# A change to a kernel

A Trainium2 kernel in Tile for eight cores. Each change is traced through the code before it is run; then its result is given, and at the end why.

## The inputs

From the reference program:

~~~python
D_MODEL = 1024
BATCH = 1
SEQ = 256
DEPTH = 1
CHUNK = 64
Q_BLOCK = 128
POOL_WINDOWS = (2, 4, 8, 16)
N_POOL_GROUPS = len(POOL_WINDOWS)
POOL_WIDTH = D_MODEL // 2
POOL_GROUP = POOL_WIDTH // N_POOL_GROUPS
N_HEADS = 4
HEAD_DIM = D_MODEL // 16
V_HEAD_DIM = 2 * HEAD_DIM
QK_WIDTH = N_HEADS * 2 * HEAD_DIM
ATTN_WIDTH = N_HEADS * V_HEAD_DIM
ROT_DIM = HEAD_DIM // 4
ROPE_THETA = 500000.0
N_BRANCHES = 2
IN_WIDTH = POOL_WIDTH + 2 * QK_WIDTH + ATTN_WIDTH + N_BRANCHES * D_MODEL
N_EXPERTS = 32
TOP_K = 4
D_EXPERT = D_MODEL
SWIGLU_LIMIT = 7.0
SWIGLU_ALPHA = 1.702
NORM_EPS = 1e-6
kernel_name = "hybrid_pool_diffattn_moe_block"
_drawn_inputs = setup_float32
def setup_float32(seed: int = 0) -> dict:
    key = jax.random.key(0)
    ks = jax.random.split(key, 26)
    f32 = jnp.float32
    nrm = lambda k, shape, sc: jax.random.normal(k, shape, f32) * sc
    L, D, E, F = DEPTH, D_MODEL, N_EXPERTS, D_EXPERT
    return {
        "x": nrm(ks[0], (BATCH, SEQ, D), 1.0),
        "mix_norm_g": 1.0 + nrm(ks[1], (L, D), 0.05),
        "w_in": nrm(ks[2], (L, D, IN_WIDTH), D ** -0.5),
        "b_branch_gate": nrm(ks[3], (L, N_BRANCHES * D), 0.02),
        "pool_w": nrm(ks[4], (L, N_POOL_GROUPS, POOL_GROUP, POOL_GROUP), POOL_GROUP ** -0.5),
        "pool_scale": 1.0 + nrm(ks[5], (L, POOL_WIDTH), 0.1),
        "pool_up": nrm(ks[6], (L, POOL_WIDTH, D), POOL_WIDTH ** -0.5),
        "q_norm_g": 1.0 + nrm(ks[7], (L, HEAD_DIM), 0.05),
        "k_norm_g": 1.0 + nrm(ks[8], (L, HEAD_DIM), 0.05),
        "lambda_q1": nrm(ks[9], (L, HEAD_DIM), 0.1),
        "lambda_k1": nrm(ks[10], (L, HEAD_DIM), 0.1),
        "lambda_q2": nrm(ks[11], (L, HEAD_DIM), 0.1),
        "lambda_k2": nrm(ks[12], (L, HEAD_DIM), 0.1),
        "subln_g": 1.0 + nrm(ks[13], (L, V_HEAD_DIM), 0.05),
        "attn_up": nrm(ks[14], (L, ATTN_WIDTH, D), ATTN_WIDTH ** -0.5),
        "w_out": nrm(ks[15], (L, D, D), D ** -0.5),
        "ffn_norm_g": 1.0 + nrm(ks[16], (L, D), 0.05),
        "router_w": nrm(ks[17], (L, D, E), D ** -0.5),
        "router_b": nrm(ks[18], (L, E), 0.01),
        "exp_w_gate": nrm(ks[19], (L, E, D, F), D ** -0.5),
        "exp_b_gate": nrm(ks[20], (L, E, F), 0.02),
        "exp_w_up": nrm(ks[21], (L, E, D, F), D ** -0.5),
        "exp_b_up": nrm(ks[22], (L, E, F), 0.02),
        "exp_w_down": nrm(ks[23], (L, E, F, D), F ** -0.5),
        "exp_b_down": nrm(ks[24], (L, E, D), 0.02),
    }
def setup_float32(seed=0):
    import zlib
    import numpy as np
    out = dict(_drawn_inputs(seed))
    spreads = {}
    factors = {'b_branch_gate': 3.16,
     'lambda_k1': 5.419,
     'exp_b_gate': 7.054,
     'exp_b_up': 8.0,
     'exp_b_down': 6.691}
    for name, (base, spread) in spreads.items():
        noise = np.random.default_rng([zlib.crc32(name.encode()), seed]).standard_normal(out[name].shape)
        drawn = base * np.exp(spread * noise) if base else spread * noise
        out[name] = __import__('jax').numpy.asarray(drawn.astype(out[name].dtype))
    for name, factor in factors.items():
        out[name] = (out[name] * factor).astype(out[name].dtype)
    return out
def setup_inputs():
    return {k: jnp.asarray(v).astype(jnp.bfloat16) for k, v in setup_float32(0).items()}
~~~

## The kernel

This version passes the check below. Parts that the changes do not touch are left out, as marked.

~~~python
import numpy as np
import ml_dtypes
import concourse.bass as bass
from concourse import mybir
from concourse.kernels.custom_comms.operand import get_peer_info
from concourse.libnrt import PhysicalAddress, logical_to_physical_core_id
BF = mybir.dt.bfloat16
F32 = mybir.dt.float32
ALU = mybir.AluOpType
ACTF = mybir.ActivationFunctionType
AX = mybir.AxisListType
ALL8 = ("core_a", "core_b", "hbm")
NE = 4
CAP = 64
ARMS = 512
THR = 64
EPS = 1e-6
DEPTH = 1 << 20
EARLY = 3 << 18
SHALLOW = ()
BLOCKS = ((0, 512), (512, 768), (768, 1024))
def input_shard_spec():
    return {
        "w_out": (None, ALL8[:2], None),
        "pool_up": (None, None, ALL8[:2]),
        "attn_up": (None, None, ALL8[:2]),
        "exp_w_gate": (None, ALL8, None, None),
        "exp_b_gate": (None, ALL8, None),
        "exp_w_up": (None, ALL8, None, None),
        "exp_b_up": (None, ALL8, None),
        "exp_w_down": (None, ALL8, None, None),
        "exp_b_down": (None, ALL8, None),
    }
def _tables():
    bf = ml_dtypes.bfloat16
    core = np.zeros((8, 128, 352), np.float32)
# ... lines 37 to 75 left out
    for j in range(4):
        msk[j, 384 + 32 * j:416 + 32 * j] = 1.0
    return core.astype(bf), com, msk.astype(bf)
def kernel(tc, ins, outs):
    nc = tc.nc
# ... lines 81 to 88 left out
    with ExitStack() as st:
        cp = st.enter_context(tc.sbuf_pool(name="const", bufs=1))
        rp = st.enter_context(tc.sbuf_pool(name="recv", bufs=1))
        wp = st.enter_context(tc.sbuf_pool(name="wts", bufs=1))
        pp = st.enter_context(tc.psum_pool(name="ps", bufs=1))
        def bank(i, shape, dt=F32, name="pb"):
            return pp.tile(shape, dt, name=f"{name}", tag=f"bank{i}")
        every = rp.tile([128, 8, 128], BF, name="every")
        big = rp.tile([128, 2048], BF, name="big")
        rs1 = rp.tile([128, 2, 1024], BF, name="rs1")
        H2 = rp.tile([128, 4, 2, 256], BF, name="H2")
        comb4 = rp.tile([128, 2, 4], F32, name="comb4")
# ... lines 101 to 104 left out
        rs2 += [rp.tile([128, 2, hi - lo], BF, name=f"rs2_{lo}")[:] for lo, hi in blocks[1:]]
        outg += [rp.tile([128, (hi - lo) // 128, 256], BF, name=f"outg_{lo}")[:] for lo, hi in blocks[1:]]
# ... lines 107 to 110 left out
        sems2 = [(cc.sems[5 + 2 * b], cc.sems[6 + 2 * b]) for b in range(len(blocks))]
        def send(sem, n, m, key, pieces):
            for arm in tc.SwitchCoreId([mybir.EngineType.Pool], n=ARMS):
                me = arm.logical % 8
                groups = {}
                for t in range(me - me % n, me - me % n + n):
                    to = PhysicalAddress.from_phys(
                        logical_to_physical_core_id(arm.logical - me + t, node_id_4=arm.node_id_4, trn_type="TRN2"),
                        node_id=arm.node_id_4)
                    reach = get_peer_info(arm.pa, to).peer_dma_mask if to != arm.pa else 0xFFFF
                    groups.setdefault((reach.bit_count(), key(t), reach), []).append(to)
                used, moves = 0, []
                for (_, k, reach), tos in sorted(groups.items(), key=lambda g: g[0]):
                    free = [e for e in range(16) if (reach & ~used) >> e & 1][:m]
                    assert len(free) == m
# ... lines 126 to 131 left out
        ones = cp.tile([128, 128], BF, name="ones")
        nc.vector.memset(ones[:], 1.0)
        half_c = cp.tile([128, 8], F32, name="half_c")
        nc.vector.memset(half_c[:], -0.5)
        epsc = cp.tile([128, 1], F32, name="epsc")
        nc.vector.memset(epsc[:], EPS)
        tl = cp.tile([128, 1], F32, name="tl")
        nc.scalar.activation(tl[:], epsc[:], ACTF.Sqrt)
        xt = cp.tile([128, 2, 1024], BF, name="xt", tag="A4", bufs=1)
        xr = ins["x"][0].rearrange("(h p) d -> p h d", p=128)
        nc.sync.dma_start(out=xt[:, 0, :], in_=xr[:, 0, :])
        comf = cp.tile([128, 144], F32, name="comf")
# ... lines 144 to 146 left out
        rows = cp.tile([28, 128], BF, name="rows")
# ... lines 148 to 150 left out
        rw = cp.tile([128, 4, 2, 32], BF, name="rw")
        nc.scalar.dma_start(out=rw[:].rearrange("p c j e -> p c (j e)"),
                          in_=ins["router_w"][0].rearrange("(c i j) e -> i c (j e)", c=4, j=2))
        rowg = cp.tile([3, 64], BF, name="rowg")
        rowb = cp.tile([8, 128], BF, name="rowb")
        nc.vector.memset(rowb[:], 0.0)
        ident = com[:, 0:128]
        onesf = cp.tile([128, 128], F32, name="onesf")
        nc.vector.memset(onesf[:], 1.0)
        ebias = cp.tile([128, 2, NE, 128], BF, name="ebias")
        bd = cp.tile([128, 1024], BF, name="bd")
# ... lines 162 to 164 left out
        wx = cp.tile([128, 8, 256], BF, name="wx", tag="q4", bufs=3)
        nc.sync.dma_start(out=wx[:], in_=w_in[:, :, bass.ds((pid % 4) * 512 + (pid // 4) * 256, 256)])
        core = cp.tile([128, 352], BF, name="core")
        nc.sync.dma_start(out=core[:], in_=t_core[bass.ds(pid, 1), :, :].rearrange("o p f -> p (o f)"))
        wg = cp.tile([128, 8, 256], BF, name="wg", tag="q4", bufs=3)
        nc.sync.dma_start(out=wg[:], in_=w_in[:, :, bass.ds((pid % 2) * 1024 + (pid // 2) * 256 + 2048, 256)])
        cf = comf[:, 96:144]
        msk = cp.tile([4, 512], BF, name="msk")
# ... lines 173 to 179 left out
        pw = cp.tile([128, 128], BF, name="pw")
        nc.sync.dma_start(out=pw[:], in_=ins["pool_w"][0, bass.ds(pid // 2, 1)].rearrange("o c d -> c (o d)"))
        up = cp.tile([128, 4, 256], BF, name="up")
# ... lines 183 to 187 left out
        wo = cp.tile([128, 2, 1024], BF, name="wo", tag="q4", bufs=3)
        nc.sync.dma_start(out=wo[:], in_=ins["w_out"][0].rearrange("(k p) d -> p k d", p=128))
        hG = [wp.tile([128, 1, 1024], BF, name=f"hG{i}", tag=f"hG{i}", bufs=1) for i in range(2)]
# ... lines 191 to 194 left out
        def load(key, shape, src):
            t = wp.tile(shape, BF, name="w_%s_%d_%d_%d" % key, tag="w", bufs=54)
            d = nc.sync.dma_start(out=t[:], in_=src)
            dmas.append((d.ins, shape[1] * shape[2] * 256))
            total = 0
            for prev, size in reversed(dmas):
                total += size
                if total > (EARLY if len(dmas) in SHALLOW else DEPTH):
                    tc.add_manual_dep(d.ins, prev.name, mybir.DependencyInfo(
                        mybir.DependencyClass.Sync, mybir.DependencyReason.DATA), reason="weight queue depth")
                    break
            wtiles[key] = t
        for e in range(NE):
# ... lines 208 to 212 left out
            if e < NE - 1:
                for q in range(8):
                    load(("d", e, q, 0), [128, 1, 1024], src[:, q:q + 1, :])
            else:
                for b, (lo, hi) in enumerate(blocks):
                    cuts = range(0, 9, 1024 // (hi - lo))
                    for f0, f1 in zip(cuts, cuts[1:]):
                        key = ("d", e, f0, 1000 + lo)
                        load(key, [128, f1 - f0, hi - lo], src[:, f0:f1, lo:hi])
                        for f in range(f0, f1):
                            wlast[lo, f] = wtiles[key][:, f - f0, :]
        def wdown(e, f, lo):
            if e < NE - 1:
                return wtiles["d", e, f, 0][:, 0, :], 0
            return wlast[lo, f], lo
        def after(d, e):
            tc.add_manual_dep(d.ins, e.ins.name, mybir.DependencyInfo(
                mybir.DependencyClass.NoSync, mybir.DependencyReason.DATA), reason="order")
            return d
        def after_h(d):
            return after(d, hd)
        def warm(n, d, b=7):
            pd = bank(b, [128, 256], name="pd")
            for _ in range(n):
                last = nc.tensor.matmul(pd[:], ones[:], core[:, 0:256], start=True, stop=True)
                if d is not None:
                    after(last, d)
            return last
        pd0 = bank(7, [128, 128], name="pd0")
        for _ in range(22):
            nc.tensor.matmul(pd0[:], ones[:], ones[:], start=True, stop=True)
        junk = cp.tile([128, 1024], BF, name="junk")
        ss1 = cp.tile([128, 2], F32, name="ss1")
        r1 = cp.tile([128, 2], F32, name="r1")
        def rsqrt_of(dst, ss, n, scale):
            nc.vector.tensor_scalar(dst, ss, scale, EPS, ALU.mult, ALU.add)
            return nc.gpsimd.tensor_tensor(dst, dst, half_c[0:dst.shape[0], 0:n], ALU.pow)
        colsT = cp.tile([128, 11], F32, name="colsT")
        gm1 = cp.tile([128, 8], F32, name="gm1")
        pc = bank(6, [128, 28], BF, name="pc")
        nc.tensor.transpose(pc[:], rows[:], ident[0:28, 0:28])
        nc.vector.tensor_scalar(gm1[:], pc[:, 0:8], -1.0, None, ALU.add)
        half_f = cp.tile([128, 8], F32, name="half_f")
        nc.vector.tensor_copy(half_f[:, 0:2], core[:, 256:258])
        nc.vector.tensor_copy(half_f[:, 2:8], core[:, 269:275])
        hT = [cp.tile([128, 2, 256], BF, name=f"hT{i}", tag=f"hx{i}", bufs=1) for i in range(4)]
        for a in range(8):
# ... lines 260 to 262 left out
            hd = nc.vector.tensor_copy(hT[a // 2][:, a % 2, :], pt[:])
            hs = nc.scalar.activation(hG[a // 2][:, a % 2, :], pt[:], ACTF.Copy, scale=gm1[:, a:a + 1])
        s3 = cp.tile([3, 128], BF, name="s3")
        nc.vector.tensor_copy(s3[:], core[0:3, 275:276].to_broadcast([3, 128]))
# ... lines 267 to 271 left out
        cm = cp.tile([128, 2, 24], F32, name="cm")
        cf16 = cf[:, 0:32].rearrange("p (h k) -> p h k", h=2)
        nc.vector.tensor_scalar(cm[:, :, 0:8], cf16[:, :, 0:8], half_f[:, 2:3], half_f[:, 3:4], ALU.mult, ALU.add)
        nc.vector.tensor_scalar(cm[:, :, 8:16], cf16[:, :, 8:16], half_f[:, 2:3], None, ALU.mult)
        nc.vector.tensor_scalar(cm[:, :, 16:24], cf[:, 32:48].rearrange("p (h k) -> p h k", h=2), half_f[:, 2:3],
                                None, ALU.mult)
        G = cp.tile([128, 2, 4, 64], F32, name="G", tag="t2", bufs=5)
        SN = cp.tile([128, 2, 4, 16], F32, name="SN")
# ... lines 280 to 288 left out
        for h in range(2):
            after(nc.scalar.activation(junk[:], xt[:, h, :], ACTF.Square, accum_out=ss1[:, h:h + 1]), hs)
        nc.scalar.activation(r1[:], ss1[:], ACTF.Sqrt, bias=epsc[:], scale=1.0 / 1024)
        pow1 = nc.vector.reciprocal(r1[:], r1[:])
        r1q = cp.tile([128, 2], F32, name="r1q")
        nc.vector.tensor_tensor(r1q[:], r1[:], r1[:], ALU.mult)
        nc.vector.tensor_scalar(r1q[:], r1q[:], 1.0 / 64, None, ALU.mult)
        diag = cp.tile([128, 2, 128], F32, name="diag", tag="diag", bufs=1)
        for h in range(2):
            nc.vector.tensor_scalar(diag[:, h, :], ident, r1[:, h:h + 1], None, ALU.mult)
        r1x = cp.tile([128, 2, 2], F32, name="r1x")
# ... lines 300 to 308 left out
        isel = cp.tile([128, 2, 128], BF, name="isel")
        for h in range(2):
            nc.vector.tensor_scalar(isel[:, h, :], ident, half_f[:, h:h + 1], None, ALU.mult)
        uind = cp.tile([4, 128], BF, name="uind")
        after_h(nc.vector.tensor_scalar(uind[:], msk[:, 0:128], half_f[0:4, 7:8], None, ALU.mult))
        qT = cp.tile([128, 2, 128], BF, name="qT")
        nc.vector.memset(qT[:], 0.0)
        sq = cp.tile([128, 8, 64], F32, name="sq", tag="t2", bufs=5)
        qk4 = prj[:].rearrange("p h (j d) -> p (h j) d", d=64)
        nc.scalar.activation(sq[:], qk4, ACTF.Square)
        ssq = cp.tile([128, 8], F32, name="ssq")
        qn = cp.tile([128, 8, 64], F32, name="qn", tag="t2", bufs=5)
        qr = cp.tile([128, 2, 2, 2, 64], BF, name="qr", tag="qr", bufs=1)
        rt = cp.tile([128, 8, 16], F32, name="rt")
# ... lines 323 to 325 left out
        for h in range(2):
            nc.vector.tensor_scalar(ssq[:, 4 * h:4 * h + 4], ssq[:, 4 * h:4 * h + 4], r1q[:, h:h + 1], EPS, ALU.mult, ALU.add)
        nc.scalar.activation(ssq[:], ssq[:], ACTF.Sqrt)
        nc.vector.reciprocal(ssq[:], ssq[:])
        nc.vector.tensor_tensor(rt[:, :, 0:8], qk4[:, :, 8:16], S8[:, :, 0:8], ALU.mult)
        nc.vector.tensor_tensor(rt[:, :, 8:16], qk4[:, :, 0:8], S8[:, :, 8:16], ALU.mult)
        nc.vector.tensor_tensor(qn[:], qk4, G8, ALU.mult)
        nc.vector.tensor_tensor(qn[:, :, 0:16], qn[:, :, 0:16], rt[:], ALU.add)
        for h in range(2):
            nc.vector.tensor_scalar(ssq[:, 4 * h:4 * h + 4], ssq[:, 4 * h:4 * h + 4], r1x[:, h, 0:1], r1x[:, h, 1:2],
                                    ALU.mult, ALU.add)
        qnj = qn[:].rearrange("p (h j m) d -> p j h m d", h=2, j=2)
        ssj = ssq[:].rearrange("p (h j m) -> p j h m", h=2, j=2)
        for j in range(2):
            sv = nc.vector.tensor_tensor(qr[:, j], qnj[:, j],
                                         ssj[:, j].unsqueeze(3).to_broadcast([128, 2, 2, 64]), ALU.mult)
        send(S_Q, 4, 8, lambda t: t % 4 // 2, lambda me, k: [(qr[:, k].rearrange("p h m d -> p (h m d)"),
                                                       rcv[:, me % 4].rearrange("p h d -> p (h d)"))])
        colsB = cp.tile([128, 8], F32, name="colsB")
# ... lines 345 to 347 left out
        lp = cp.tile([64, 2], F32, name="lp")
# ... lines 349 to 351 left out
        s0 = cp.tile([8, 128], BF, name="s0")
# ... lines 353 to 355 left out
        gsub = cp.tile([128, 128], F32, name="gsub")
        after(nc.scalar.mul(gsub[:], pgs[:], 0.8), sv)
        cnt_i = cp.tile([128, 192], mybir.dt.int32, name="cnt_i", tag="ex0", bufs=1)
        after(nc.gpsimd.iota(cnt_i[:, 0:128], pattern=[[1, 128]], base=0, channel_multiplier=-1), last_row)
        nc.gpsimd.iota(cnt_i[:, 128:192], pattern=[[1, 64]], base=1, channel_multiplier=0)
        Lst = cp.tile([128, 128], BF, name="Lst")
        after(nc.vector.tensor_scalar(Lst[:], cnt_i[:, 0:128], 0.0, None, ALU.is_gt), sv)
        count = cp.tile([128, 64], F32, name="count")
        after(nc.vector.tensor_copy(count[:], cnt_i[:, 128:192]), sv)
        iota = count[:]
        if THR < CAP:
            first = cp.tile([128, 64], F32, name="first")
# ... lines 368 to 370 left out
        le = cp.tile([128, 2], F32, name="le")
        after(nc.scalar.activation(le[:], pls[:], ACTF.Exp), sv)
        lam = cp.tile([128, 1], F32, name="lam")
        nc.vector.tensor_scalar(lam[:], le[:, 1:2], le[:, 0:1], -0.2, ALU.subtract, ALU.add)
        prb = bank(5, [128, 256], name="prb")
        nc.tensor.matmul(prb[:], onesf[:], diag[:].rearrange("p h t -> p (h t)"), start=True, stop=True)
        rB = cp.tile([128, 256], F32, name="rB", tag="rB", bufs=1)
# ... lines 378 to 387 left out
        kT = cp.tile([128, 256], BF, name="kT")
# ... lines 389 to 400 left out
        pT = cp.tile([128, 128], BF, name="pT")
# ... lines 402 to 404 left out
        mine = cp.tile([128, 2, 128], BF, name="mine")
        nc.scalar.activation(mine[:, 0, :], pyg[:], ACTF.Copy, scale=colsT[:, 10:11])
        mx = cp.tile([128, 2], F32, name="mx")
        nc.vector.reduce_max(mx[:], psc[:], AX.X)
        nmx = cp.tile([128, 2], F32, name="nmx")
        nc.vector.tensor_scalar(nmx[:], mx[:], -0.125, None, ALU.mult)
        ex = cp.tile([128, 2, 256], BF, name="ex", tag="t1", bufs=1)
        sm = cp.tile([128, 2], F32, name="sm")
        eT = cp.tile([128, 2, 256], BF, name="eT", tag="qr", bufs=1)
        po = bank(6, [128, 2, 128], name="po")
        for m in range(2):
            nc.scalar.activation(ex[:, m, :], psc[:, m, :], ACTF.Exp, bias=nmx[:, m:m + 1], scale=0.125,
                                 accum_out=sm[:, m:m + 1])
        for m in range(2):
# ... lines 419 to 426 left out
        rs = cp.tile([128, 2], F32, name="rs")
        nc.vector.reciprocal(rs[:], sm[:])
        nc.vector.tensor_tensor(rs[:, 1:2], rs[:, 1:2], lam[:], ALU.mult)
        o1 = cp.tile([128, 128], F32, name="o1")
        nc.vector.tensor_scalar(o1[:], po[:, 0, :], rs[:, 0:1], None, ALU.mult)
        nc.vector.scalar_tensor_tensor(o1[:], po[:, 1, :], rs[:, 1:2], o1[:], ALU.mult, ALU.add)
        so = cp.tile([128, 1], F32, name="so")
        nc.scalar.activation(junk[:, 0:128], o1[:], ACTF.Square, accum_out=so[:])
        rsqrt_of(so[:], so[:], 1, 1.0 / 128)
        ob = cp.tile([128, 128], BF, name="ob")
# ... lines 437 to 440 left out
        mo = nc.vector.tensor_copy(mine[:, 1, :], poT[:])
        send(S_O, 8, 4, lambda t: t % 2, lambda me, k: [(mine[:, k], every[:, me])])
        rb = cp.tile([1, 32], BF, name="rb")
        after(nc.gpsimd.dma_start(out=rb[:], in_=ins["router_b"][:, :]), pow1)
        g2r = cp.tile([4, 256], BF, name="g2r")
        after(nc.gpsimd.dma_start(out=g2r[:], in_=ins["ffn_norm_g"][0].rearrange("(c f) -> c f", c=4)), pow1)
        after(nc.gpsimd.dma_start(out=ebias[0:8, 0], in_=ins["exp_b_gate"][0].rearrange("e (a p) -> a e p", p=128)), pow1)
        after(nc.gpsimd.dma_start(out=ebias[0:8, 1], in_=ins["exp_b_up"][0].rearrange("e (a p) -> a e p", p=128)), pow1)
        after(nc.gpsimd.dma_start(out=bd[0:NE, :], in_=ins["exp_b_down"][0]), pow1)
        blk = cp.tile([128, 8, 64], BF, name="blk")
# ... lines 451 to 457 left out
        th = cp.tile([128, 2, 256], F32, name="th", tag="t2", bufs=5)
        after(nc.vector.tensor_tensor(th[:], pg[:], rB[:].unsqueeze(1).to_broadcast([128, 2, 256]), ALU.mult), sv)
        for s in range(2):
            nc.scalar.activation(th[:, s, :], th[:, s, :], ACTF.Tanh, bias=colsT[:, 8 + s:9 + s], scale=0.5)
        px2 = bank(0, [128, 256], name="px2")
        def own_rows(src, first):
            for q in range(4):
                for h in range(2):
                    lhs = core[:, 288 + 32 * h:320 + 32 * h] if first else com[:, 128 + 32 * h:160 + 32 * h]
                    d = nc.tensor.matmul(px2[32 * q:32 * q + 32, :], lhs, src[:, h, 256 * q:256 * q + 256],
                                         start=first and h == 0, stop=not first and h == 1, skip_group_check=True)
            return d
        pre = own_rows(xt, True)
        pg2 = bank(1, [128, 256], name="pg2")
        pre = after(nc.tensor.matmul(pg2[:], msk[:, 384:512], g2r[:], start=True, stop=True), pre)
        g2b = cp.tile([128, 256], F32, name="g2b", tag="diag", bufs=1)
        after(nc.scalar.copy(g2b[:], pg2[:]), mo)
        sumq = cp.tile([128, 4, 32], F32, name="sumq")
# ... lines 476 to 480 left out
        mT = cp.tile([128, 2, 256], BF, name="mT")
        for k in range(2):
            py = bank(3 - k, [128, 256], name=f"py{k}")
            for g in range(4):
                after(nc.tensor.matmul(py[:], up[:, g, 128 * k:128 * k + 128], ev[:, 256 * g:256 * g + 256],
                                       start=g == 0, stop=g == 3), pre)
            nc.vector.scalar_tensor_tensor(mT[:, k, :], th[:, k, :], 1.0, py[:], ALU.add, ALU.mult)
        part = cp.tile([128, 2, 1024], BF, name="part", tag="B4", bufs=1)
        pxs = [bank(4 + i, [128, 512], name=f"px{i}") for i in range(4)]
# ... lines 490 to 494 left out
        for i in range(4):
            h, n = divmod(i, 2)
            if n == 0:
                nc.vector.tensor_scalar(part[:, h, 512 * n:512 * n + 512], pxs[i][:], 0.5, None, ALU.mult)
            else:
                nc.scalar.mul(part[:, h, 512 * n:512 * n + 512], pxs[i][:], 0.5)
        cc.remote_dma_broadcast_einops(rs1[:], part[:], remote_sem=S_R1, rearrange="R (S p) h c -> S (R p) h c")
        cc.wait_inc(S_R1, 16, acquire=[rs1[:]])
        own_rows(rs1, False)
        s2 = cp.tile([128, 2], F32, name="s2")
        nc.scalar.activation(junk[:, 0:256], px2[:], ACTF.Square, accum_out=s2[:, 0:1])
        x2 = cp.tile([128, 256], F32, name="x2")
        nc.vector.tensor_copy(x2[:], px2[:])
        ps2 = bank(1, [128, 1], name="ps2")
        nc.tensor.matmul(ps2[:], sumq[:].rearrange("p j m -> p (j m)"), s2[:, 0:1], start=True, stop=True)
        xg = cp.tile([128, 256], F32, name="xg", tag="rB", bufs=1)
        nc.vector.tensor_scalar(s2[:, 1:2], ps2[:], 1.0 / 1024, EPS, ALU.mult, ALU.add)
        nc.gpsimd.tensor_tensor(s2[:, 1:2], s2[:, 1:2], half_c[:, 0:1], ALU.pow)
        nc.vector.tensor_tensor(xg[:], x2[:], g2b[:], ALU.mult)
        h2 = cp.tile([128, 256], BF, name="h2")
        nc.vector.tensor_scalar(h2[:], xg[:], s2[:, 1:2], None, ALU.mult)
        send(S_H, 8, 8, lambda t: 0, lambda me, k: [
            (h2[16 * g:16 * g + 16, :], H2[16 * me:16 * me + 16, g // 2, g % 2, :]) for g in range(8)])
        h2l = cp.tile([128, 256], BF, name="h2l")
# ... lines 519 to 522 left out
        h2T = cp.tile([128, 4, 128], BF, name="h2T", tag="t1", bufs=1)
# ... lines 524 to 531 left out
        lg = cp.tile([32, 32], F32, name="lg")
        nc.vector.tensor_copy(lg[:], pl[:])
        m8 = cp.tile([32, 8], F32, name="m8")
        nc.vector.max(m8[:], lg[:])
        i8 = cp.tile([32, 8], mybir.dt.uint32, name="i8")
        nc.vector.max_index(i8[:], m8[:], lg[:])
        i4 = cp.tile([32, 4], F32, name="i4")
        nc.vector.tensor_scalar(i4[:], i8[:, 0:4], 1.0, None, ALU.add)
        nm = cp.tile([32, 1], F32, name="nm")
        nc.vector.tensor_scalar(nm[:], m8[:, 0:1], -1.0, None, ALU.mult)
        e4 = cp.tile([32, 4], F32, name="e4")
        se = cp.tile([32, 1], F32, name="se")
        nc.scalar.activation(e4[:], m8[:, 0:4], ACTF.Exp, bias=nm[:], accum_out=se[:])
        nc.vector.reciprocal(se[:], se[:])
        oh = cp.tile([32, 4, 32], F32, name="oh")
        nc.vector.tensor_tensor(oh[:], count[0:32, 0:32].unsqueeze(1).to_broadcast([32, 4, 32]),
                                i4[:].unsqueeze(2).to_broadcast([32, 4, 32]), ALU.is_equal)
        nc.vector.tensor_tensor(oh[:], oh[:], e4[:].unsqueeze(2).to_broadcast([32, 4, 32]), ALU.mult)
        cb = cp.tile([32, 32], F32, name="cb")
        nc.vector.reduce_sum(cb[:], oh[:].rearrange("p k e -> p e k"), AX.X)
        nc.vector.tensor_scalar(cb[:], cb[:], se[:], None, ALU.mult)
        cc.remote_dma_broadcast_einops(comb4[:], cb[:], remote_sem=S_C, rearrange="R (h p) (S e) -> S (R p) h e",
                                       sizes={"p": 16, "e": 4})
        cc.wait_inc(S_H, 64, acquire=[H2[:]])
        cc.wait_inc(S_C, 16, acquire=[comb4[:]])
        sel = cp.tile([128, 2, 4], BF, name="sel")
        nc.vector.tensor_scalar(sel[:], comb4[:], 0.0, None, ALU.is_gt)
        ppos = bank(0, [128, 2, 4], name="ppos")
        nc.tensor.matmul(ppos[:, 0, :], Lst[:], sel[:, 0, :], start=True, stop=True)
        nc.tensor.matmul(ppos[:, 1, :], ones[:], sel[:, 0, :], start=True, stop=False)
        nc.tensor.matmul(ppos[:, 1, :], Lst[:], sel[:, 1, :], start=False, stop=True)
        pcnt = bank(3, [128, 4], name="pcnt")
        for h in range(2):
            mm = nc.tensor.matmul(pcnt[:], ones[:], sel[:, h, :], start=h == 0, stop=h == 1)
        mm = warm(3, mm)
        nover = cp.tile([128, 8], F32, name="nover")
        over = cp.tile([128, 4, 4], F32, name="over")
        for k in range(4):
            nc.vector.tensor_scalar(over[:, :, k], pcnt[:], float(THR + CAP * k), None, ALU.is_gt)
        nc.vector.reduce_sum(nover[:, 0:4], over[:], AX.X)
        nc.vector.reduce_sum(nover[:, 4:5], over[:].rearrange("p e k -> p (e k)"), AX.X)
        nover_i = cp.tile([128, 8], mybir.dt.int32, name="nover_i")
        nc.vector.tensor_copy(nover_i[:, 0:5], nover[:, 0:5])
        slot = cp.tile([128, 8], F32, name="slot")
        nc.vector.scalar_tensor_tensor(slot[:], ppos[:].rearrange("p h e -> p (h e)"), 1.0,
                                       sel[:].rearrange("p h e -> p (h e)"), ALU.add, ALU.mult)
        P = cp.tile([128, 2, 4 * CAP], BF, name="P")
        for e in range(NE):
            nc.vector.tensor_tensor(P[:, :, CAP * e:CAP * e + CAP], iota.unsqueeze(1).to_broadcast([128, 2, CAP]),
                                    slot[:].rearrange("p (h e) -> p h e", h=2)[:, :, e:e + 1].to_broadcast([128, 2, CAP]),
                                    ALU.is_equal)
        P8 = P[:].rearrange("p h (e s) -> p (h e) s", e=4)
        cw = cp.tile([128, 8], F32, name="cw")
        nc.vector.tensor_scalar(cw[:], comb4[:].rearrange("p h e -> p (h e)"), 0.5, None, ALU.mult)
        Pw = cp.tile([128, 2, 4 * CAP], BF, name="Pw")
        cpad = cp.tile([128, 2, 128], BF, name="cpad")
        nc.vector.memset(cpad[:], 0.0)
        XT = []
        def gather(e, mm=mm):
            px = bank(2 + e, [128, 8, CAP], name=f"pxt{e}")
            x_ = cp.tile([128, 8, CAP], BF, name=f"XT{e}", tag=f"hx{e}", bufs=1)
            for i in range(2):
                for a in range(4 * i, 4 * i + 4):
                    for h in range(2):
                        after(nc.tensor.matmul(px[:, a, :], H2[:, a // 2, h, 128 * (a % 2):128 * (a % 2) + 128],
                                               P[:, h, CAP * e:CAP * e + CAP], start=h == 0, stop=h == 1), mm)
                if i == 0:
                    nc.vector.tensor_copy(x_[:, 0:4, :], px[:, 0:4, :])
                else:
                    nc.scalar.copy(x_[:, 4:8, :], px[:, 4:8, :])
            XT.append(x_)
        gather(0)
        gather(1)
        halves = {}
        def half_up(e, j, fill=()):
            if e == 1 and j == 1:
                overflow()
            k = ("exp_w_gate", "exp_w_up")[j]
            ps = bank(j, [128, 512], name=f"pgu{e}_{j}")
            seq(nc.tensor.matmul(ps[:], ebias[:, j, e, :], blk[:].rearrange("p f s -> p (f s)"), start=True, stop=False,
                                 skip_group_check=True))
            fill = list(fill)
            for a in range(8):
                if fill:
                    fill.pop(0)()
                w = wtiles[k, e, a, 0][:, 0, :]
                for f in range(8):
                    seq(nc.tensor.matmul(ps[:, 64 * f:64 * f + 64], w[:, 128 * f:128 * f + 128], XT[e][:, a, :],
                                         start=False, stop=a == 7, skip_group_check=True))
            halves[j] = ps
            if j == 1:
                a_ = cp.tile([128, 8, CAP], BF, name="ae", tag="ae", bufs=2)
                swiglu(halves[0][:], ps[:], a_[:].rearrange("p f s -> p (f s)"), 128)
                halves[2] = a_
                return a_
        last_mm = None
        def seq(d):
            nonlocal last_mm
            if last_mm is not None:
                after(d, last_mm)
            last_mm = d
            return d
        def swiglu(pg_, pu_, dst, n):
            g = cp.tile([n, 512], F32, name="ge", tag="q4", bufs=3)
            nc.vector.tensor_scalar(g[:], pg_, 7.0, None, ALU.min)
            t = cp.tile([n, 512], F32, name="te", tag="q4", bufs=3)
            nc.scalar.activation(t[:], g[:], ACTF.Tanh, scale=0.851)
            u = cp.tile([n, 512], F32, name="ue", tag="q4", bufs=3)
            nc.vector.tensor_scalar(u[:], pu_, 7.0, -7.0, ALU.min, ALU.max)
            nc.vector.scalar_tensor_tensor(t[:], t[:], 1.0, g[:], ALU.add, ALU.mult)
            nc.vector.scalar_tensor_tensor(dst, u[:], 1.0, t[:], ALU.add, ALU.mult)
        part2 = [cp.tile([128, 2, hi - lo], BF, name=f"part2_{lo}", tag=("A4", "hx0", "hx1")[i], bufs=1) for i, (lo, hi) in enumerate(blocks)]
        fin = [cp.tile([128, 256], BF, name=f"fin_{lo}") for lo, hi in blocks]
        orr = out[0].rearrange("(h p) d -> p h d", p=128)
        def overflow():
            total = nc.values_load(nover_i[0:1, 4:5], min_val=0, max_val=16)
            with tc.If(total > 0):
                with tc.For_i(0, NE, 1) as e:
                    rest = cp.tile([128, 2], F32, name="rest")
                    nc.vector.tensor_scalar(rest[:], slot[:].rearrange("p (h e) -> p h e", h=2)[:, :, bass.ds(e, 1)]
                                            .rearrange("p h o -> p (h o)"), float(-THR), None, ALU.add)
                    we = cp.tile([128, 2], F32, name="we")
                    nc.vector.tensor_copy(we[:], cw[:].rearrange("p (h e) -> p h e", h=2)[:, :, bass.ds(e, 1)]
                                          .rearrange("p h o -> p (h o)"))
                    eb = [cp.tile([1, 1024], BF, name=f"eb{j}", tag="t2", bufs=5) for j in range(2)]
                    for j, k in enumerate(("exp_b_gate", "exp_b_up")):
                        nc.gpsimd.dma_start(out=eb[j][:], in_=ins[k][0, bass.ds(e, 1), :])
                    n_e = nc.values_load(nover_i[0:1, bass.ds(e, 1)], min_val=0, max_val=4)
                    with tc.For_i(0, n_e, 1):
                        Po = cp.tile([128, 2, CAP], BF, name="Po")
                        Pwo = cp.tile([128, 2, CAP], BF, name="Pwo")
                        for h in range(2):
                            nc.vector.tensor_scalar(Po[:, h, :], count[:], rest[:, h:h + 1], None, ALU.is_equal)
                            nc.vector.tensor_scalar(Pwo[:, h, :], Po[:, h, :], we[:, h:h + 1], None, ALU.mult)
                        nc.vector.tensor_scalar(rest[:], rest[:], float(-CAP), None, ALU.add)
                        pxo = bank(2, [128, 8, CAP], name="pxo")
                        for a in range(8):
                            for h in range(2):
                                nc.tensor.matmul(pxo[:, a, :], H2[:, a // 2, h, 128 * (a % 2):128 * (a % 2) + 128], Po[:, h, :],
                                                 start=h == 0, stop=h == 1)
                        XO = cp.tile([128, 8, CAP], BF, name="XO", tag="hx0", bufs=1)
                        nc.vector.tensor_copy(XO[:], pxo[:])
                        pto = bank(3, [128, 256], BF, name="pto")
                        for i in range(2):
                            for h in range(2):
                                nc.tensor.transpose(pto[64 * i:64 * i + 64, 128 * h:128 * h + 128], Pwo[:, h, :], ident)
                        PTo = cp.tile([128, 256], BF, name="PTo", tag="qr", bufs=1)
                        nc.vector.tensor_copy(PTo[:], pto[:])
                        def piece(k, q):
                            t = cp.tile([128, 2, 1024], BF, name="wo_piece", tag="A4" if q % 2 == 0 else "B4", bufs=1)
                            nc.gpsimd.dma_start(out=t[:], in_=ins[k][0, bass.ds(e, 1), 256 * q:256 * q + 256, :]
                                                .rearrange("o (a p) f -> p (o a) f", p=128))
                            return t
                        pgu = [bank(2 + j, [128, 512], name=f"pgo{j}") for j in range(2)]
                        for j, k in enumerate(("exp_w_gate", "exp_w_up")):
                            for n in range(2):
                                nc.tensor.matmul(pgu[j][64 * n:64 * n + 64, :], ones[0:1, 0:64],
                                                 eb[j][:, 512 * n:512 * n + 512], start=True, stop=False, skip_group_check=True)
                            for q in range(4):
                                w = piece(k, q)
                                for i in range(2):
                                    for n in range(2):
                                        nc.tensor.matmul(pgu[j][64 * n:64 * n + 64, :], XO[:, 2 * q + i, :],
                                                         w[:, i, 512 * n:512 * n + 512],
                                                         start=False, stop=q == 3 and i == 1, skip_group_check=True)
                        as_ = cp.tile([128, 512], BF, name="as_", tag="t2", bufs=5)
                        swiglu(pgu[0][:], pgu[1][:], as_[:], 128)
                        pao = [bank(2 + n, [128, 4, CAP], BF, name=f"pao{n}") for n in range(2)]
                        for f in range(8):
                            r = 64 * (f // 4)
                            nc.tensor.transpose(pao[f // 4][:, f % 4, :], as_[r:r + 64, 128 * (f % 4):128 * (f % 4) + 128],
                                                ident[r:r + 64, r:r + 64])
                        ao = cp.tile([128, 8, CAP], BF, name="ao", tag="ae", bufs=2)
# ... lines 705 to 707 left out
                        for q in range(4):
                            w = piece("exp_w_down", q)
                            for n in range(2):
                                for i in range(2):
                                    nc.tensor.matmul(yo_[64 * n:64 * n + 64, :], ao[:, 2 * q + i, :],
                                                     w[:, i, 512 * n:512 * n + 512], start=q == 0 and i == 0,
                                                     stop=q == 3 and i == 1, skip_group_check=True)
                        yo = cp.tile([128, 512], BF, name="yo", tag="t2", bufs=5)
                        nc.vector.tensor_copy(yo[:], yo_[:])
                        for n in range(2):
                            for h in range(2):
                                nc.tensor.matmul(acc[h][n][:], PTo[64 * n:64 * n + 64, 128 * h:128 * h + 128],
                                                 yo[64 * n:64 * n + 64, :], start=False, stop=False,
                                                 skip_group_check=True)
        flip = [0]
        def evac(dst, src):
            flip[0] ^= 1
            if flip[0]:
                nc.vector.tensor_copy(dst, src)
            else:
                nc.scalar.copy(dst, src)
        def tables():
            gather(2)
            gather(3)
            nc.vector.tensor_tensor(Pw[:].rearrange("p h (e s) -> p (h e) s", e=4), P8,
                                    cw[:].unsqueeze(2).to_broadcast([128, 8, CAP]), ALU.mult)
            nc.vector.tensor_copy(cpad[:, :, 0:4], comb4[:])
            pwt = [bank(6 + i, [128, 2, 256], BF, name=f"pwt{i}") for i in range(2)]
            pct = bank(2, [128, 256], BF, name="pct")
            for e in (0, 2, 3):
                for i in range(2):
                    es = i if e == 0 else e
                    for h in range(2):
                        nc.tensor.transpose(pwt[e // 2][64 * i:64 * i + 64, e % 2, 128 * h:128 * h + 128],
                                            Pw[:, h, CAP * es:CAP * es + CAP], ident)
            for h in range(2):
                nc.tensor.transpose(pct[:, 128 * h:128 * h + 128], cpad[:, h, :], ident)
            PwT = cp.tile([128, 4, 256], BF, name="PwT")
            for i in range(2):
                nc.vector.tensor_copy(PwT[:, 2 * i:2 * i + 1 + i, :], pwt[i][:, 0:1 + i])
            combT = cp.tile([128, 256], BF, name="combT")
            nc.scalar.copy(combT[:], pct[:])
            acc = [[bank(4 + 2 * h + n, [128, 512], name=f"acc{h}{n}") for n in range(2)] for h in range(2)]
            for h in range(2):
                for n in range(2):
                    nc.tensor.matmul(acc[h][n][:], combT[:, 128 * h:128 * h + 128], bd[:, 512 * n:512 * n + 512],
                                     start=True, stop=False, skip_group_check=True)
            return PwT, acc
        def down_one(e, acts, between=None):
            yb = [bank(2 + n, [128, 512], name=f"yb{e}{n}") for n in range(2)]
            y = cp.tile([128, 1024], BF, name="y", tag="t2", bufs=5)
            def chunk(n, q):
                lo, hi = 512 * n, 512 * n + 512
                for i in range(2):
                    if e == 1:
                        w = wdown(i, q, lo)[0]
                        seq(nc.tensor.matmul(yb[n][64 * i:64 * i + 64, :], acts[i][:, q, :], w[:, lo:hi],
                                             start=q == 0, stop=q == 7, skip_group_check=True))
                        continue
                    w, off = wdown(e, 2 * q + i, lo)
                    seq(nc.tensor.matmul(yb[n][64 * i:64 * i + 64, :], acts[0][:, 2 * q + i, :], w[:, lo:hi],
                                         start=q == 0, stop=q == 3, skip_group_check=True))
            def done(n):
                evac(y[:, 512 * n:512 * n + 512], yb[n][:])
            nq = 8 if e == 1 else 4
            for q in range(nq):
                chunk(0, q)
            done(0)
            rest = [lambda q=q: chunk(1, q) for q in range(nq)] + [lambda: done(1)]
            if between is not None:
                between(rest)
            else:
                for r in rest:
                    r()
            def spread():
                for n in range(2):
                    for h in range(2):
                        seq(nc.tensor.matmul(acc[h][n][:], PwT[:, e if e > 1 else 0, 128 * h:128 * h + 128],
                                             y[:, 512 * n:512 * n + 512], start=False, stop=False, skip_group_check=True))
            return spread
        half_up(0, 0)
        act0 = half_up(0, 1)
        PwT, acc = tables()
        half_up(1, 0)
        act1 = half_up(1, 1)
        half_up(2, 0)
        spread = down_one(1, (act0, act1))
        act2 = half_up(2, 1)
        spread()
        half_up(3, 0)
        spread = down_one(2, (act2,), lambda rest: half_up(3, 1, [lambda: None, lambda: None] + rest))
        act = halves[2]
        spread()
        last_mm = warm(6, last_mm, 3)
        e = NE - 1
        y = cp.tile([128, 1024], BF, name="y", tag="t2", bufs=5)
        free = iter((0, 1, 2, 3))
        quarters = [[(c, bank(next(free), [128, 256], name=f"yl{c}")) for c in range(lo, hi, 256)] for lo, hi in blocks]
        prev = last_mm
        def order(d):
            nonlocal prev
            if prev is not None:
                after(d, prev)
            prev = d
        def down(b, q0, q1):
            lo = blocks[b][0]
            ds = []
            for q in range(q0, q1):
                for c, yq in quarters[b]:
                    for i in range(2):
                        w = wdown(e, 2 * q + i, lo)[0]
                        order(nc.tensor.matmul(yq[64 * i:64 * i + 64, :], act[:, 2 * q + i, :], w[:, c - lo:c - lo + 256],
                                               start=q == 0, stop=q == 3, skip_group_check=True))
        def scatter(b):
            lo, hi = blocks[b]
            n = lo // 512
            cols = slice(lo - 512 * n, hi - 512 * n)
            for j, (c, yq) in enumerate(quarters[b]):
                if j == 0:
                    nc.scalar.copy(y[:, c:c + 256], yq[:])
                else:
                    nc.vector.tensor_copy(y[:, c:c + 256], yq[:])
            for h in range(2):
                order(nc.tensor.matmul(acc[h][n][:, cols], PwT[:, e, 128 * h:128 * h + 128], y[:, lo:hi],
                                       start=False, stop=True, skip_group_check=True))
            nc.scalar.copy(part2[b][:, 0, :], acc[0][n][:, cols])
            nc.vector.tensor_copy(part2[b][:, 1, :], acc[1][n][:, cols])
            cc.remote_dma_broadcast_einops(rs2[b], part2[b][:], remote_sem=sems2[b][0],
                                           rearrange="R (S p) h c -> S (R p) h c")
        down(0, 0, 4)
        scatter(0)
        down(1, 0, 4)
        down(2, 0, 2)
        scatter(1)
        down(2, 2, 4)
        scatter(2)
        for b, (blo, bhi) in enumerate(blocks):
            s_r, s_o = sems2[b]
            cc.wait_inc(s_r, 16, acquire=[rs2[b]])
            q0, q1 = blo // 256, bhi // 256
            rows_ = slice(32 * q0, 32 * q1)
            pf = bank(b % 2, [128, 256], name=f"pf{b}")
            for q in range(q0, q1):
                for h in range(2):
                    sm_ = nc.tensor.matmul(pf[32 * q:32 * q + 32, :], com[:, 128 + 32 * h:160 + 32 * h],
                                     rs2[b][:, h, 256 * q - blo:256 * q - blo + 256], start=h == 0, stop=h == 1,
                                     skip_group_check=True)
                    after(sm_, prev)
            nc.vector.tensor_tensor(fin[b][rows_, :], pf[rows_, :], x2[rows_, :], ALU.add)
            cc.remote_dma_broadcast_einops(outg[b], fin[b][rows_, :], remote_sem=s_o, repeat="R (g p) c -> S (R p) g c", sizes={"p": 16})
            cc.wait_inc(s_o, 16, acquire=[outg[b]])
            for q in range(q0, q1):
                nc.sync.dma_start(out=orr[:, :, 256 * q:256 * q + 256], in_=outg[b][:, 2 * (q - q0):2 * (q - q0) + 2, :])
~~~

## The check

Each version is built for the chip and then run in the instruction-level simulator with its race detector on. The run must end, and the outputs must be finite and agree with the reference within bounds. A version can fail by a data race, a semaphore race, a deadlock, NaN or inf, wrong values, a read of memory that it has not written, or a refusal by the build. The simulator fills memory that was never written with NaN and refuses most reads of bytes that still belong to an earlier tile. Tile gives a tile its slot at its first write; tiles of one tag take their slots in the order in which the code first writes them, while other ready work may be reordered; a deadlock over slots is found when the kernel is built.

## Change 1, to the kernel above

~~~diff
--- before.py
+++ after.py
@@ -618,10 +618,19 @@
                 for f in range(8):
                     seq(nc.tensor.matmul(ps[:, 64 * f:64 * f + 64], w[:, 128 * f:128 * f + 128], XT[e][:, a, :],
                                          start=False, stop=a == 7, skip_group_check=True))
-            halves[j] = ps
-            if j == 1:
+            if j == 0:
+                g = cp.tile([128, 512], F32, name="ge", tag="q4", bufs=3)
+                nc.vector.tensor_scalar(g[:], ps[:], 7.0, None, ALU.min)
+                t = cp.tile([128, 512], F32, name="te", tag="t2", bufs=5)
+                nc.scalar.activation(t[:], g[:], ACTF.Tanh, scale=0.851)
+                nc.vector.scalar_tensor_tensor(t[:], t[:], 1.0, g[:], ALU.add, ALU.mult)
+                halves[0] = t
+            else:
                 a_ = cp.tile([128, 8, CAP], BF, name="ae", tag="ae", bufs=2)
-                swiglu(halves[0][:], ps[:], a_[:].rearrange("p f s -> p (f s)"), 128)
+                u = cp.tile([128, 512], F32, name="ue", tag="q4", bufs=3)
+                nc.vector.tensor_scalar(u[:], ps[:], 7.0, -7.0, ALU.min, ALU.max)
+                nc.vector.scalar_tensor_tensor(a_[:].rearrange("p f s -> p (f s)"), u[:], 1.0, halves[0][:],
+                                               ALU.add, ALU.mult)
                 halves[2] = a_
                 return a_
         last_mm = None
@@ -785,6 +794,10 @@
                         seq(nc.tensor.matmul(acc[h][n][:], PwT[:, e if e > 1 else 0, 128 * h:128 * h + 128],
                                              y[:, 512 * n:512 * n + 512], start=False, stop=False, skip_group_check=True))
             return spread
+        def skip():
+            pass
+        def both(fs):
+            return lambda: [f() for f in fs]
         half_up(0, 0)
         act0 = half_up(0, 1)
         PwT, acc = tables()
@@ -795,7 +808,7 @@
         act2 = half_up(2, 1)
         spread()
         half_up(3, 0)
-        spread = down_one(2, (act2,), lambda rest: half_up(3, 1, [lambda: None, lambda: None] + rest))
+        spread = down_one(2, (act2,), lambda rest: half_up(3, 1, [skip, skip, skip, both(rest[:2]), skip, skip, both(rest[2:4]), rest[4]]))
         act = halves[2]
         spread()
         last_mm = warm(6, last_mm, 3)
~~~

### Trace

1. Hunks in order.
 - Hunk 1, `half_up`: removes `halves[j] = ps` and the call `swiglu(halves[0][:], ps[:], ...)`. For j == 0 it adds `ge` (tag q4, 3 slots), `te` (tag t2, 5 slots), three operations on bank 0, and `halves[0] = t`. For j == 1 it adds `ue` (q4) and two operations that read bank 1 and `halves[0]`.
 - Hunk 2: adds the Python helpers `skip` and `both`.
 - Hunk 3: changes the fill list of `half_up(3, 1, ...)`, which places the chunks of `down_one(2)`, banks 2 and 3, and `y` in t2.

2. Does the arithmetic survive the split? Old: g = min(gate, 7), t = tanh(0.851 g), u = clamp(up), t = (t + 1) g, dst = (u + 1) t. New j == 0 computes g, the tanh and `t[:], t[:], 1.0, g[:], ALU.add, ALU.mult`. New j == 1 computes u and `u[:], 1.0, halves[0][:], ALU.add, ALU.mult`. The five operations keep their operands and dtypes. Only the position of u moves, and nothing else depends on it.

3. Are the operands legal? `tensor_scalar(g[:], ps[:], ...)` has one PSUM input and an fp32 SBUF output. The ScalarE tanh is SBUF to SBUF. Each `scalar_tensor_tensor` has two SBUF inputs, both starting at partition 0, so the Trainium skill's VectorE page (two inputs in different quadrants) has no case here. The output `a_[:].rearrange("p f s -> p (f s)")` is [128, 512] against the [128, 512] inputs. The in-place `t` uses the same element order for reading and writing, and no GpSimd operation touches PSUM.

4. Is `halves[0]` always the right expert's tile? Calls run (0,0), (0,1), (1,0), (1,1), (2,0), `down_one(1)`, (2,1), (3,0), `down_one(2)` with (3,1) inside. Each (e,1) is preceded by (e,0) with no other (e',0) between, so `halves[0]` is te0, te1, te2, te3 in turn. te is fully written by the tanh before any read. `halves[1]` is no longer set; the printed readers use `halves[0]` inside `half_up` and `act = halves[2]`, and the latter is still set.

5. Bank 0. Previously its tile stayed live until the call for j == 1. Now its only reader is `tensor_scalar(g[:], ps[:], 7.0, None, ALU.min)`, which depends on the last matmul into the bank. The next `pgu{e}_0` takes the bank after that read; Tile orders PE and DVE on a bank. Bank 1 is read by the u operation alone, before `pgu{e+1}_1`. Two engines on one bank at once is the hazard that the Trainium skill's PSUM page names; the tracked dependencies on `ps` close it for both banks.

6. Slot size of t2. te is 512 × 4 = 2048 bytes per partition. `G` is 2·4·64·4 = 2048, `th` is 2·256·4 = 2048, `y` is 1024·2 = 2048. The slot maximum does not grow, and no tag or buffer is added, so SBUF is unchanged.

7. Count of t2 slots. Can te make the tag run out?
 - First trip: `th` is last read by the `mT` operations, well before te0. te0 is freed by the write of act0.
 - te1 is taken in (1,0), and (1,1) begins with `overflow()`. te1 therefore stays live across the `tc.If`. Inside, the outer loop takes eb0 and eb1 and the inner loop takes `as_` and `yo`. Total: te1 + 2 + 1 + 1 = 5, and the tag has 5 slots. `as_` is finished (the transposes into `pao`) before `yo` is written.
 - Later: te2 in (2,0), y1 in `down_one(1)`, te2 freed in (2,1), y1 freed by `spread`; then te3 and y2, and finally y3. Two or three are live.
 G, sq and qn have their last printed uses in the q/k preparation, so they hold nothing here. Lines 280-288 and the other omitted parts cannot be read for further t2 tiles. Five suffices on the printed lines.

8. Does a tile held across the conditional break the loop's allocation? Nothing inside the `If` names te1, and its only later reader is the final operation of (1,1). act0 in tag ae already has that shape, held across the block while `ao` takes the second slot. The loops take only slots that are free on entry, four of them, and give them back.

9. Count of q4 slots. wx, wg and wo belong to earlier phases; the last printed use of wo precedes `part`. New order: ge0, ue0, ge1, then overflow's ge, te, ue, then ue1, ge2, ue2, ge3, ue3. Overflow needs all three slots through `swiglu`. Is ge1 still held? Its last reader is `scalar_tensor_tensor(t[:], t[:], 1.0, g[:], ...)` in (1,0), coded before the block and dependent only on gate matmuls also coded before it. Nothing in that chain waits for anything inside the block, so ge1 returns before the three are needed. ue1 is first written after the block.

10. Can q4 and t2 wait on each other? ge_e waits for bank 0's matmuls; te_e waits for ge_e and a t2 slot; ue_e waits for bank 1's matmuls. y1 is first written by `done(0)` after te2 in code order, and te2 needs only gate-2 matmuls, which the `seq` chain places before the `down_one(1)` chunks. y2 likewise follows te3. No cycle appears.

11. The fill list. For e = 2, nq = 4, so `rest` = chunk(1,0), chunk(1,1), chunk(1,2), chunk(1,3), done(1): five entries. The fill has eight: a = 0, 1, 2 skip; a = 3 runs chunks 0 and 1; a = 4, 5 skip; a = 6 runs chunks 2 and 3; a = 7 runs `rest[4]`. `if fill: fill.pop(0)()` runs for eight values of a, so all eight are consumed. An entry dropped at the end would leave half of `y` unwritten; the eight pops exclude that. `both(fs)` binds its own slice, so no late-binding error arises.

12. Does `done(1)` come after all of bank 3's accumulation? chunk(1,3) with stop=True is issued at a = 6, and done(1) at a = 7. The evacuation depends on the tile's matmuls. `spread()` runs after `half_up(3,1)` returns, so both halves of y have been written. Interleaving bank 3 groups with bank 1 matmuls does not share a zero region, as the Trainium skill's PSUM page confines a `first_mm` clear to its own bank and quadrants.

13. Weight slots, tag w with 54. The chunks of expert 2 are delayed by a few steps, so their tiles free later. Lines 208-212 are omitted, but `half_up` names eight pieces each for gate and up, giving 24 tiles per expert for e = 0, 1, 2. The 16 gate and up pieces of expert 3 end at tile 88, needing 88 − 54 = 34 releases. By (3,1) experts 0 and 1 alone have released 48. The remaining down pieces are first used after `spread()`. The delay starves nothing.

14. Weighing. The riskiest new access is the read of `halves[0]`, te1, after the conditional block whose loops use four t2 tiles. The five-slot count of step 7 closes it, with q4 closed by step 9. Some doubt remains in the exact fit of both tags around the block and in the omitted tiles. The forecast is that the version passes.

Verdict before the run: it passes the check (chance of passing: 86 in 100).

### Result

The version passed the check.

## Why change 1 passed

A near version deadlocked:

~~~text
concourse.bass_interp.DeadlockException: Deadlock detected!
Tile ge_2924 (needed by I-2789, BassTileConditionalBlock from kernel.py::657) is waiting for a slot of tag 'q4' of pool 'const' (bufs=3); only 1 of that tag's slots is held (by te_2772), but this control-flow block can't start until as many are free as its body uses.
[cut]
~~~

From that version to this one:

~~~diff
--- before.py
+++ after.py
@@ -622,5 +622,5 @@
                 g = cp.tile([128, 512], F32, name="ge", tag="q4", bufs=3)
                 nc.vector.tensor_scalar(g[:], ps[:], 7.0, None, ALU.min)
-                t = cp.tile([128, 512], F32, name="te", tag="q4", bufs=3)
+                t = cp.tile([128, 512], F32, name="te", tag="t2", bufs=5)
                 nc.scalar.activation(t[:], g[:], ACTF.Tanh, scale=0.851)
                 nc.vector.scalar_tensor_tensor(t[:], t[:], 1.0, g[:], ALU.add, ALU.mult)
~~~

The place where this split could most easily break is the tile that now lives from `half_up(1, 0)` to the end of `half_up(1, 1)`, because `half_up` calls `overflow()` at `e == 1 and j == 1`, between them. The block under `tc.If(total > 0)` calls `swiglu`, whose `ge`, `te` and `ue` all carry `tag="q4", bufs=3`.

The near version put the new `te` in q4. Its message says that `ge_2924`, needed by the conditional block, waits for a q4 slot, that one slot "is held (by te_2772)", and that the block "can't start until as many are free as its body uses". The body needs three and two are free. By the code the holder is expert 1's `te`, since expert 0's is read last in `half_up(0, 1)`; it is released only by the final operation of `half_up(1, 1)`, which the code writes after the block.

The rule comes from the message: a control-flow block starts only when the slots needed by the tiles first written in its body are free.

The line that keeps this version right is `name="te", tag="t2", bufs=5`. In t2 the body writes two `eb`, `as_` and `yo`, at most four, so with `te` held five suffice. In q4 `ge` is read last before the block, so all three slots come free. The original kernel ran its whole `swiglu` for expert 1 after the block.

On a chip. No chip run of this version is shown, and a pass in the simulator leaves that open.

The trace in hindsight. The forecast was right. Steps 7 and 9 decided it: they count t2 as one held plus four, and show q4 empty at the block.

The counts of step 13 hold: three experts at 24 make 72, and 72 + 16 = 88; experts 0 and 1 have released 16 + 16 + 8 + 8 = 48 tiles by (3,1). Step 1 is false in "three operations on bank 0": only the `tensor_scalar` for `g` reads bank 0, as step 5 says, and the other two work in SBUF. The forecast does not rest on that.

Step 13 rests on the left-out load lines and step 7 on unseen t2 tiles. The pass settles both doubts for the simulator; whether the overflow branch executed is not shown.

To carry over. When a change makes a tile live across a Tile conditional block, add the tiles of its tag that the block's body needs to the ones held outside, and compare the sum with `bufs`.
